# A change to a kernel

A Trainium2 kernel in raw Bass. Each change is traced through the code before it is run; then its result is given, and at the end why.

## The inputs

From the reference program:

~~~python
D_MODEL = 1024
BATCH = 1
SEQ = 256
DEPTH = 1
MEM_LEN = 256
HEAD_DIM = 64
MIX_WIDTH = D_MODEL
DA_WIDTH = MIX_WIDTH // 2
SB_WIDTH = MIX_WIDTH - DA_WIDTH
DA_HEADS = DA_WIDTH // (2 * HEAD_DIM)
DA_V = 2 * HEAD_DIM
SB_HEADS = SB_WIDTH // HEAD_DIM
DA_Q_COLS = DA_HEADS * 2 * HEAD_DIM
DA_K_COLS = DA_HEADS * 2 * HEAD_DIM
DA_V_COLS = DA_HEADS * DA_V
SB_COLS = SB_HEADS * HEAD_DIM
IN_COLS = DA_Q_COLS + DA_K_COLS + DA_V_COLS + 3 * SB_COLS
ROT_DIM = HEAD_DIM // 4
ROPE_THETA = 500000.0
X_HEADS = 4
X_HEAD_DIM = D_MODEL // X_HEADS
D_FF = 4 * D_MODEL
Q_BLOCK = 128
EPS = 1e-6
CHUNK = 64
MLA_HEADS = 8
MLA_Q_RANK = 384
MLA_KV_RANK = 256
MLA_NOPE = 64
MLA_ROPE = 32
MLA_V = 64
MLA_QK = MLA_NOPE + MLA_ROPE
ROPE_THETA_2 = 10000.0
RWKV_HEADS = 8
RWKV_HEAD = 64
RWKV_DIM = RWKV_HEADS * RWKV_HEAD
W_LORA = 64
A_LORA = 64
G_LORA = 128
LN_X_EPS = 64e-5
MIX_WIDTH_2 = MLA_HEADS * MLA_V + RWKV_DIM
MLA_COLS = MLA_Q_RANK + MLA_KV_RANK + MLA_ROPE
PEER_HEADS = 8
def setup_inputs(seed=0):
    out = dict(first_inputs(seed))
    for name, value in second_inputs(seed + 1).items():
        if name != "x":
            out[name + "_2"] = value
    return out
def setup_inputs(seed=0):
    import zlib
    import numpy as np
    out = dict(_drawn_inputs(seed))
    spreads = {}
    factors = {'g_subln': 2.806,
     'g_cross': 7.766,
     'g_mem': 6.357,
     'g_cq_2': 5.359,
     'g_qnorm_2': 5.255,
     'g_knorm_2': 5.545,
     'g_attn_out_2': 24.994,
     'ln_x_w_2': 51.645,
     'ln_x_b_2': 55.638,
     'g_ffn_2': 18.121,
     'r_k_2': 3.914}
    for name, (base, spread) in spreads.items():
        noise = np.random.default_rng([zlib.crc32(name.encode()), seed]).standard_normal(out[name].shape)
        drawn = base * np.exp(spread * noise) if base else spread * noise
        out[name] = __import__('jax').numpy.asarray(drawn.astype(out[name].dtype))
    for name, factor in factors.items():
        out[name] = (out[name] * factor).astype(out[name].dtype)
    return out
~~~

## The kernel

This version passes the check below. Parts that the changes do not touch are left out, as marked.

~~~python
import math
from collections import deque
from contextlib import ExitStack
import numpy as np
import concourse.bass as bass
from concourse import mybir
F32 = mybir.dt.float32
F32R = mybir.dt.float32r
BF16 = mybir.dt.bfloat16
I32 = mybir.dt.int32
U32 = mybir.dt.uint32
ALU = mybir.AluOpType
ACT = mybir.ActivationFunctionType
AX = mybir.AxisListType.X
NRAW, NSP = 4, 3
ORDER = [("w_in_a", 16, 1024, 1), ("w_in_t", 8, 1024, 1), ("w_xk", 8, 1024, 1), ("w_xv", 8, 1024, 1), ("w_out", 8, 1024, 1),
         ("w_xq", 8, 1024, 1), ("w_xo", 8, 1024, 1), ("w_up", 32, 1024, 1), ("w_down", 32, 1024, 1), ("w_mla", 8, 672, 1),
         ("w_rwkv_0", 4, 1024, 1), ("w_uq", 3, 768, 1), ("w_ukv", 2, 1024, 1), ("w_rwkv_1", 6, 1024, 1), ("w_rwkv_2", 4, 1024, 1), ("w_lora", 1, 1024, 0), ("w_o", 8, 1024, 1),
         ("w_pq", 16, 1024, 1), ("sub_keys", 2, 1024, 0), ("eu", 128, 1024, 1), ("ev", 128, 1024, 1)]
ON_POOL = ("w_xk", "w_xv", "w_rwkv_0", "w_rwkv_1", "w_rwkv_2", "eu", "ev")
NEG = -1e30
class Op:
    def __init__(self, eng):
        self.eng, self.sem, self.val, self.need, self.dma = eng, None, 0, False, False
class Queues:
    def __init__(self):
        self.q = {e: [] for e in ("pe", "dve", "act", "pool", "sp")}
# ... lines 28 to 42 left out
    def dma(self, eng, out, in_, sem, val, *waits):
        op = self.add(eng, lambda e: e.dma_start(out, in_), *waits)
        op.sem, op.val, op.dma = sem, val, True
        return op
    def number(self, sems):
        for eng, q in self.q.items():
            n = 0
            for op, _, _ in q:
                if op.need and not op.dma:
                    n += 1
                    op.sem, op.val = sems[eng], n
# ... lines 54 to 72 left out
SIZE = {F32: 4, F32R: 4, I32: 4, U32: 4, BF16: 2}
class Mem:
    def __init__(self, nc, at, end):
        self.nc, self.at, self.end = nc, at, end
    def sub(self):
        return Mem(self.nc, self.at, self.end)
    def __call__(self, name, shape, dt=F32):
        t = self.nc.alloc_sbuf_tensor_at(name, shape, dt, offset=self.at)
        self.at += int(np.prod(shape[1:])) * SIZE[dt]
        self.at = (self.at + 31) // 32 * 32
        assert self.at <= self.end, (name, self.at, self.end)
        return t
def bc(ap, axis, n):
    u = ap.unsqueeze(axis)
    shape = list(u.shape)
    shape[axis] = n
    return u.to_broadcast(shape)
def constants():
    p = np.arange(128)[:, None]
    f = np.arange(128)[None, :]
    one = lambda m: m.astype(np.float32)
    add = lambda m: np.where(m, 0.0, NEG).astype(np.float32)
    c = {"ident": one(p == f), "iota": np.broadcast_to(np.arange(128, dtype=np.float32), (128, 128)),
         "iota16": np.broadcast_to(np.arange(16, dtype=np.float32), (128, 16))}
    d = {}
    z = np.zeros((128, 128), np.float32)
    d["maskA"] = np.concatenate([z, add(f <= p)], 1)
    d["maskM"] = np.concatenate([z, add(f // 64 <= p // 64)], 1)
    d["maskS"] = one(p < f)
    d["negtri"] = -one(p >= f)
    d["negones"] = -np.ones((128, 128), np.float32)
    d["blk"] = one(p // 64 == f // 64)
    d["hsel"] = one(p // 64 == np.arange(2)[None, :])
# ... lines 106 to 113 left out
    d["rst"] = np.broadcast_to(one(np.arange(256)[None, :] % 64 != 0), (128, 256))
    f1 = np.float32(500000.0) ** (-np.arange(0, 16, 2, dtype=np.float32) / np.float32(16))
    f2 = np.float32(10000.0) ** (-np.arange(16, dtype=np.float32) / np.float32(16))
    d["invf"] = np.broadcast_to(np.concatenate([f1, f2]).astype(np.float32), (128, 24))
    return c, d
def offsets(d):
    off, n = {}, 0
    for k, v in d.items():
        off[k] = (n, n + v.shape[1])
        n += v.shape[1]
    return off, n
def build(nc, T, poff, outs, stop=99):
    coff, ncc = offsets(constants()[0])
    doff, ncd = offsets(constants()[1])
    npar = max(b for _, b in poff.values())
    Q = Queues()
    ctx = ExitStack()
    with ctx:
        sems = {e: ctx.enter_context(nc.semaphore("s_" + e)) for e in Q.q}
        base = (nc.sbuf_base + 31) // 32 * 32
        fence = ctx.enter_context(nc.sbuf_tensor("fence", [128, (nc.sbuf_bytes_remaining - 64) // 4], F32))
        P = Mem(nc, base, nc.sbuf_base // 32 * 32)
        def sbuf(m, name, shape, dt=F32):
            return m(name, shape, dt)
        def PE(fn, *w): return Q.add("pe", fn, *w)
        def V(fn, *w): return Q.add("dve", fn, *w)
        def A(fn, *w): return Q.add("act", fn, *w)
        def G(fn, *w): return Q.add("pool", fn, *w)
        nload = [0]
        def load(eng, out, in_, *w):
            nload[0] += 1
            return Q.dma(eng, out, in_, ctx.enter_context(nc.semaphore(f"ld{nload[0]}")), 16, *w)
# ... lines 146 to 148 left out
        for i in range(8):
            b = Bank()
            b.t = ctx.enter_context(nc.psum_tensor(f"ps{i}", [128, 512], F32))
            b.rel = []
            banks.append(b)
        def bank(): return banks.popleft()
        def free(b, *ops):
            b.rel = list(ops)
            banks.append(b)
        raw = sbuf(P, "raw", [128, NRAW, 1024])
        spl = sbuf(P, "spl", [128, NSP, 2, 1024], F32R)
        rsem = [ctx.enter_context(nc.semaphore(f"raw{i}")) for i in range(NRAW)]
# ... lines 161 to 165 left out
        def issue(i):
            nm, j, n, _ = pieces[i]
            t_dma[i] = Q.dma("sp", raw[:, i % NRAW, 0:n], T[nm][j], rsem[i % NRAW], 16 * (i // NRAW + 1), rawfree.get(i - NRAW))
        def raw_done(i, op):
            rawfree[i] = op
            if i + NRAW < len(pieces):
                issue(i + NRAW)
        def split(i):
# ... lines 174 to 184 left out
            f = G if nm in ON_POOL else V
            b = f(lambda e: e.tensor_tensor(l, r, h.bitcast(F32), ALU.subtract), a, w)
            last_in_slot[s_] = i
            t_hl[i] = (a, b)
            raw_done(i, b)
        def ahead():
            while state["split"] < len(pieces) and state["split"] <= state["use"] + NSP - 1:
                i = state["split"]
                if i not in t_dma:
                    break
                if pieces[i][3]:
                    before = last_in_slot.get(nsplit[0] % NSP)
                    if before is not None and before not in wfree:
                        break
                split(i)
                state["split"] += 1
        def wnext(nm, j):
            i = state["use"]
            assert pieces[i][:2] == (nm, j), (pieces[i], nm, j)
            ahead()
            assert state["split"] > i
            state["use"] += 1
            n = pieces[i][2]
            if not pieces[i][3]:
                return raw[:, i % NRAW, 0:n], None, t_dma[i], i
            return spl[:, slot_of[i], 0, 0:n], spl[:, slot_of[i], 1, 0:n], t_hl[i], i
        def wdone(i, op):
            wfree[i] = op
            if not pieces[i][3]:
                raw_done(i, op)
            ahead()
        cst = sbuf(P, "cst", [128, ncc])
        par = sbuf(P, "par", [128, npar])
        hA_at = P.at
        hA = sbuf(P, "hA", [128, 2, 1024])
        x_at = P.at
        xhl = sbuf(P, "xhl", [128, 2, 8, 256], F32R)
        xT = (xhl[:, 0, :, :], xhl[:, 1, :, :])
        stats = sbuf(P, "stats", [128, 96])
        neghalf = sbuf(P, "neghalf", [128, 1])
        S_AD = P.sub()
        dst = sbuf(S_AD, "dst", [128, ncd])
        rows = sbuf(S_AD, "rows", [128, 2496])
        hx = sbuf(S_AD, "hx", [128, 2, 2, 1024])
        hB, xn = hx[:, 0, :, :], hx[:, 1, :, :]
        junk = sbuf(S_AD, "junk", [128, 1024])
        pos = sbuf(S_AD, "pos", [128, 4], I32)
        def C(k): return cst[:, coff[k][0]:coff[k][1]]
        def D(k): return dst[:, doff[k][0]:doff[k][1]]
        def par_(k): return par[:, poff[k][0]:poff[k][1]]
        ident = C("ident")
        t_half = G(lambda e: e.memset(neghalf[:, :], -0.5))
        x_r = T["x"].rearrange("(t p) d -> p t d", p=128)
        t_x = load("act", hA[:, :, :], x_r)
        t_c = load("act", cst[:, :], T["cst"])
        t_par = load("act", par[:, :], T["par"])
        t_pos = load("act", pos[:, :], T["pos"])
        t_d = load("act", dst[:, :], T["dst"])
        t_rows = load("act", rows[:, :], T["rows"])
        for i in range(NRAW):
            issue(i)
        nstat = [0]
        def stat():
            nstat[0] += 1
            return stats[:, nstat[0] - 1:nstat[0]]
        def mm(out, l, r, st, sp, *w):
            return PE(lambda e: e.matmul(out, l, r, start=st, stop=sp), *w)
        def tp(out, in_, *w):
            n = in_.shape[0]
            return PE(lambda e: e.transpose(out, in_, ident[0:n, 0:n]), t_c, *w)
        def vts(out, a, s1, s2, o0, o1, *w):
            return V(lambda e: e.tensor_scalar(out, a, s1, s2, o0, o1), *w)
        def vts1(out, a, s1, o0, *w):
            return V(lambda e: e.tensor_scalar(out, a, s1, None, o0), *w)
        def rsqrt(out, a, *w):
            h = neghalf[:, 0:1].to_broadcast(list(a.shape)) if len(a.shape) == 2 else bc(neghalf[:, 0:1], 1, a.shape[1]).to_broadcast(list(a.shape))
            return G(lambda e: e.tensor_tensor(out, a, h, ALU.pow), t_half, *w)
        def vtt(out, a, b, op, *w):
            return V(lambda e: e.tensor_tensor(out, a, b, op), *w)
        def vstt(out, a, s, b, o0, o1, *w):
            return V(lambda e: e.scalar_tensor_tensor(out, a, s, b, o0, o1), *w)
        def vcopy(out, a, *w):
            return V(lambda e: e.tensor_copy(out, a), *w)
        def vred(out, a, op, *w):
            return V(lambda e: e.tensor_reduce(out, a, AX, op), *w)
        def act(out, a, f, *w, scale=1.0, bias=0.0, acc=None):
            return A(lambda e: e.activation(out, a, f, bias=bias, scale=scale, accum_out=acc), *w)
        def acopy(out, a, *w):
            return A(lambda e: e.activation(out, a, ACT.Copy), *w)
        flip = [0]
        def copy(out, a, *w):
            flip[0] ^= 1
            return (vcopy if flip[0] else acopy)(out, a, *w)
        t_junk = [None]
        def rstd(src, n, w):
            s, s2 = stat(), stat()
            a = act(junk[:, 0:src.shape[1]], src, ACT.Square, w, t_junk[0], acc=s)
            t_junk[0] = a
            v = vts(s2, s, 1.0 / n, 1e-6, ALU.mult, ALU.add, a)
            return s2, rsqrt(s2, s2, v)
        def norm(src, out, w):
            r = []
            for tb in range(2):
                s, v = rstd(src[tb], src[tb].shape[1], w[tb])
                r.append(vts1(out[tb], src[tb], s, ALU.mult, v, w[tb]))
            return r
        def to_T(src, out, nk, g, w, w2=None):
            toks = []
            for j in range(0, nk, 2):
                b = bank()
                n = min(2, nk - j)
                for k in range(n):
                    for tb in range(2):
                        last = tp(b.t[:, k * 256 + tb * 128:k * 256 + tb * 128 + 128],
                                  src[tb][:, (j + k) * 128:(j + k + 1) * 128], b.rel, w[tb])
                hl = []
                for k in range(n):
                    o = tuple(t[:, j + k, :] for t in out)
                    i = b.t[:, k * 256:(k + 1) * 256]
                    s = g[j + k] if g is not None else None
                    h, l = o
                    if s is None:
                        hl.append((acopy(h, i, last, w2), lambda a_, h=h, l=l, i=i: vtt(l, i, h.bitcast(F32), ALU.subtract, a_, w2)))
                    else:
                        hl.append((act(h, i, ACT.Copy, last, t_par, w2, scale=s),
                                   lambda a_, h=h, l=l, i=i, s=s: vstt(l, i, s, h.bitcast(F32), ALU.mult, ALU.subtract, a_, w2)))
                fin_ = hl[-1][0]
                for a_, f in hl:
                    op = f([a_, fin_])
                    toks.append([a_, op])
                free(b, op)
            return toks
        def to_T32(src, out, nk, w):
            toks = []
            for j in range(0, nk, 2):
                b = bank()
                for k in range(2):
                    for tb in range(2):
                        last = tp(b.t[:, k * 256 + tb * 128:k * 256 + tb * 128 + 128],
                                  src[tb][:, (j + k) * 128:(j + k + 1) * 128], b.rel, w[tb])
                op = copy(out[:, j:j + 2, :], b.t[:, :].rearrange("p (a b) -> p a b", a=2), last)
                free(b, op)
                toks += [op, op]
            return toks
        def gcols(k):
            return [par[:, c:c + 1] for c in range(*poff[k])]
        def evac_hl(out, a, last, *w):
            h, l = out
            x = acopy(h, a, last, *w)
            return [x, vtt(l, a, h.bitcast(F32), ALU.subtract, x, last, *w)]
        def mm3(out, l, r, st, sp, *w):
            mm(out, l[0], r[0], st, False, *w)
            mm(out, l[0], r[1], False, False, *w)
            return mm(out, l[1], r[0], False, sp, *w)
        def proj512(inT, w, W, g):
            b = [bank(), bank()]
            for j in range(4):
                wh, wl, tk, i = wnext(W, g * 4 + j)
                for k in range(2):
                    for tb in range(2):
                        cs = slice(k * 512, k * 512 + 512)
                        x = tuple(t[:, 2 * j + k, tb * 128:tb * 128 + 128] for t in inT)
                        last = mm3(b[tb].t[:, :], x, (wh[:, cs], wl[:, cs]), j + k == 0, 2 * j + k == 7,
                                   tk, w[2 * j + k], b[tb].rel if j + k == 0 else None)
                wdone(i, last)
            return b, last
        def projT(inT, w, W, n, evac):
            for j in range(0, n, 2):
                b = bank()
                c = min(2, n - j)
                for q in range(c):
                    wh, wl, tk, i = wnext(W, j + q)
                    for k in range(8):
                        cs = slice(k * 128, k * 128 + 128)
                        last = mm3(b.t[:, q * 256:q * 256 + 256], (wh[:, cs], wl[:, cs]), tuple(t[:, k, :] for t in inT),
                                   k == 0, k == 7, tk, w[k], b.rel)
                    wdone(i, last)
                free(b, evac(b, j, c, last))
# ... lines 363 to 374 left out
                    for tb, q, k in steps:
                        wh, wl, tk, i = p[q]
                        cs = slice(k * 512, k * 512 + 512)
                        kt = 2 * js[q] + k
                        b = bs[tb][g]
                        x = tuple(t[:, kt % 4, tb * 128:tb * 128 + 128] for t in inT[kt // 4]) if between else \
                            tuple(t[:, kt, tb * 128:tb * 128 + 128] for t in inT)
                        last[tb] = mm3(b.t[:, :], x, (wh[:, cs], wl[:, cs]), n + q + k == 0, n == 1 and q + k == 2,
                                       tk, w[kt], b.rel if n == 0 else None)
                        if n == 1 and q + k == 2:
                            op = vtt(out[:, tb, g * 512:g * 512 + 512], b.t[:, :], base[:, tb, g * 512:g * 512 + 512], ALU.add, last[tb], wb)
                            free(b, op)
                            r[tb].append(op)
                        if (tb, q, k) in ((1, 0, 1), (1, 1, 1)):
                            wdone(i, last[1])
            return r
        def softmax(S, n, w, M, L):
            v = vred(M, S, ALU.max, w)
            yield
            v = vts1(M, M, -1.0, ALU.mult, v)
            yield
            a = [act(S[:, h, :], S[:, h, :], ACT.Exp, v, bias=M[:, h:h + 1], acc=L[:, h:h + 1]) for h in range(n)]
            return a, a
        def run(g):
            while True:
                try:
                    next(g)
                except StopIteration as e:
                    return e.value
        trig = sbuf(S_AD, "trig", [128, 2, 2, 24])
        ang = sbuf(S_AD, "ang", [128, 2, 2, 24])
        kq = sbuf(S_AD, "kq", [128, 2, 2, 24])
        posf = sbuf(S_AD, "posf", [128, 4])
        v = vcopy(posf[:, :], pos[:, :], t_pos)
        last = None
        for tr in range(2):
            for tb in range(2):
                for bl, lo, hi in ((0, 0, 8), (1, 8, 24)):
                    last = vts1(ang[:, tr, tb, lo:hi], D("invf")[:, lo:hi], posf[:, 2 * bl + tb:2 * bl + tb + 1],
                                ALU.mult, v, t_d)
        v = last
        two_pi = 2 * math.pi
        C1 = 6.28125
        C2 = float(np.float32(round((two_pi - C1) * 2 ** 20) / 2 ** 20))
        C3 = float(np.float32(two_pi - C1 - C2))
        MAGIC = 12582912.0
        vs_ = []
        for tr in range(2):
            vs_.append(vts(kq[:, tr, :, :], ang[:, tr, :, :], 1.0 / two_pi, 0.25 * tr, ALU.mult, ALU.add, v))
        v = vts1(kq[:, :, :, :], kq[:, :, :, :], MAGIC, ALU.add, vs_)
        v = vts1(kq[:, :, :, :], kq[:, :, :, :], MAGIC, ALU.subtract, v)
        fl = lambda t: t[:, :, :, :].rearrange("p a b c -> p (a b c)")
        for cc in (C1, C2, C3):
            v = vstt(fl(ang), fl(kq), -cc, fl(ang), ALU.mult, ALU.add, v)
        v = vts1(ang[:, 1, :, :], ang[:, 1, :, :], math.pi / 2, ALU.add, v)
        v = vts(fl(ang), fl(ang), 3.1415925, -3.1415925, ALU.min, ALU.max, v)
        t_trig = act(fl(trig), fl(ang), ACT.Sin, v)
        t_tmp = [None]
        def rope(x1, x2, cos, sin, tmp, w):
            n = x1.shape[1]
            c, s = bc(cos, 1, n), bc(sin, 1, n)
            a = vtt(tmp[0], x1, c, ALU.mult, w, t_trig, t_tmp[0])
            a = vtt(tmp[1], x2, s, ALU.mult, w)
            b = vtt(tmp[2], x2, c, ALU.mult, w)
            b = vtt(tmp[3], x1, s, ALU.mult, w)
            a = vtt(x1, tmp[0], tmp[1], ALU.subtract, a, b)
            t_tmp[0] = vtt(x2, tmp[2], tmp[3], ALU.add, b)
            return [a, t_tmp[0]]
        lam = sbuf(S_AD, "lam", [128, 8])
        lj = sbuf(S_AD, "lj", [128, 128])
        rl = lambda i: rows[:, 2240 + 64 * i:2304 + 64 * i]
        v1 = vtt(lj[:, 0:64], rl(0), rl(1), ALU.mult, t_rows)
        v2 = vtt(lj[:, 64:128], rl(2), rl(3), ALU.mult, t_rows)
        v = vred(lam[:, 0:2], lj[:, :].rearrange("p (a b) -> p a b", a=2), ALU.add, v1, v2)
        a = act(lam[:, 2:4], lam[:, 0:2], ACT.Exp, v)
        v = vtt(lam[:, 4:5], lam[:, 3:4], lam[:, 2:3], ALU.subtract, a)
        t_lam = vts1(lam[:, 5:6], lam[:, 4:5], -(0.8 - 0.6 * math.exp(0.0)), ALU.add, v)
        nlam = lam[:, 5:6]
        tbs = lambda t: [t[:, tb, :] for tb in range(2)]
        S = S_AD.sub()
        qk = sbuf(S, "qk", [128, 2, 1024])
        qkT = sbuf(S, "qkT", [128, 8, 256])
        va = sbuf(S, "va", [128, 2, 512])
        vs = sbuf(S, "vs", [128, 2, 512])
        sT = sbuf(S, "sT", [128, 8, 256])
        yhl = sbuf(S, "yhl", [128, 2, 8, 256], F32R)
        yT = (yhl[:, 0, :, :], yhl[:, 1, :, :])
        kmT = sbuf(S, "kmT", [128, 8, 256])
        vm = sbuf(S, "vm", [128, 2, 1024])
        S2 = S.sub()
        P0 = sbuf(S2, "P0", [128, 8, 128])
        P1 = qk[:, :, :].rearrange("p t n -> p (t n)").rearrange("p (a b) -> p a b", b=256)
        rt = P0[:, :, :].rearrange("p a b -> p (a b)").rearrange("p (i n d) -> p i n d", i=4, n=16)
        qkf = qkT[:, :, :].rearrange("p a b -> p (a b)").rearrange("p (a b) -> p a b", b=128)
        W1T, W0T = qkf[:, 0:8, :], qkf[:, 8:12, :]
        zs = sbuf(S2, "zs", [128, 3072])
        ez = sbuf(S2, "ez", [128, 3072])
        mlr = sbuf(S2, "mlr", [128, 2, 3, 8])
        xn4 = xn.rearrange("p t n -> p (t n)").rearrange("p (i t n) -> p i t n", i=2, t=2)
        od, osq = xn4[:, 0, :, :], xn4[:, 1, :, :]
        ost = sbuf(S2, "ost", [128, 2, 8])
        R = {}
        t_mem = load("act", hB[:, :, :], T["mem"].rearrange("(t p) d -> p t d", p=128))
        n_x = norm(tbs(hA), tbs(xn), [t_x, t_x])
        w_xT = to_T(tbs(xn), xT, 8, gcols("g_mix"), n_x)
        n_m = norm(tbs(hB), tbs(xn), [[t_mem, w_xT[-1]], [t_mem, w_xT[-1]]])
        t_qk = [[], []]
        for g in range(2):
            b, last = proj512(xT, w_xT, "w_in_a", g)
            for tb in range(2):
                op = copy(qk[:, tb, g * 512:g * 512 + 512], b[tb].t[:, :], last)
                free(b[tb], op)
                t_qk[tb].append(op)
        t_rope = []
        for tb in range(2):
            xv = qk[:, tb, :].rearrange("p (n d) -> p n d", d=64)
            t_rope.append(rope(xv[:, :, 0:8], xv[:, :, 8:16], trig[:, 1, tb, 0:8], trig[:, 0, tb, 0:8],
                               [rt[:, i, :, 0:8] for i in range(4)], t_qk[tb]))
        t_v = {}
        for g, dstt, nm in ((2, va, "va"), (3, vs, "vs")):
            b, last = proj512(xT, w_xT, "w_in_a", g)
            t_v[nm] = []
            for tb in range(2):
                op = copy(dstt[:, tb, :], b[tb].t[:, :], last)
                free(b[tb], op)
                t_v[nm].append(op)
        t_sT = [None] * 8
        def ev_sT(b, j, c, last):
            op = copy(sT[:, j:j + c, :], b.t[:, 0:c * 256].rearrange("p (a b) -> p a b", a=c), last)
            for q in range(c):
                t_sT[j + q] = op
            return op
        projT(xT, w_xT, "w_in_t", 8, ev_sT)
        def memory():
            w_mT = to_T(tbs(xn), yT, 8, gcols("g_mem"), n_m)
            R["nm"] = w_mT[-1]
            yield
            t_kmT = [None] * 8
            for j in range(0, 8, 2):
                b = bank()
                for q in range(2):
                    wh, wl, tk, i = wnext("w_xk", j + q)
                    for k in range(8):
                        cs = slice(k * 128, k * 128 + 128)
# ... lines 519 to 548 left out
        def seg(kb, r):
            return slice(r * 1024, r * 1024 + 1024) if kb == 0 else slice(2048 + r * 512, 2560 + r * 512)
        t_z = []
        for r in range(2):
            for hp in range(2):
                b = bank()
                for q in range(2):
                    i = hp * 2 + q
                    last = mm(b.t[:, q * 256:q * 256 + 256], sT[64 * r:64 * r + 64, 4 + i, 0:128],
                              sT[64 * r:64 * r + 64, i, :], True, True, b.rel, t_sT[i], t_sT[4 + i])
                op = vts1(zs[:, r * 1024 + hp * 512:r * 1024 + hp * 512 + 512], b.t[:, :], 0.125, ALU.mult, last)
                free(b, op)
                t_z.append(op)
            b = bank()
            for i in range(4):
                last = mm(b.t[:, i * 128:i * 128 + 128], sT[64 * r:64 * r + 64, 4 + i, 128:256],
                          sT[64 * r:64 * r + 64, i, 128:256], True, True, b.rel)
            op = vts1(zs[:, seg(1, r)], b.t[:, :], 0.125, ALU.mult, last)
            free(b, op)
            t_z.append(op)
        t_qkT = to_T32(tbs(qk), qkT, 8, t_rope)
        t_s1, t_s0 = [], []
        for c in range(2):
            rs = slice(64 * c, 64 * c + 64)
            for hp in range(2):
                b = bank()
                for q in range(2):
                    h = hp * 2 + q
                    last = mm(b.t[:, q * 256:q * 256 + 256], qkT[rs, h, 128:256], qkT[rs, 4 + h, :], True, True,
                              b.rel, t_qkT[h], t_qkT[4 + h])
                op = vstt(P1[:, c * 4 + hp * 2:c * 4 + hp * 2 + 2, :], b.t[:, :].rearrange("p (a b) -> p a b", a=2),
                          0.125, bc(D("maskA"), 1, 2), ALU.mult, ALU.add, last, t_d)
                free(b, op)
                t_s1.append(op)
            b = bank()
            for h in range(4):
                last = mm(b.t[:, h * 128:h * 128 + 128], qkT[rs, h, 0:128], qkT[rs, 4 + h, 0:128], True, True, b.rel)
            op = vstt(P0[:, c * 4:c * 4 + 4, :], b.t[:, :].rearrange("p (a b) -> p a b", a=4),
                      0.125, bc(D("maskA")[:, 128:256], 1, 4), ALU.mult, ALU.add, last)
            free(b, op)
            t_s0.append(op)
        def stick():
            a = act(ez[:, :], zs[:, :], ACT.Abs, t_z)
            yield
            a = act(ez[:, :], ez[:, :], ACT.Exp, a, scale=-1.0)
            yield
            a = act(ez[:, :], ez[:, :], ACT.Ln, a, bias=1.0)
            yield
            v = vstt(ez[:, :], zs[:, :], 0.0, ez[:, :], ALU.max, ALU.add, a)
            def diag(t, kb):
                if kb == 0:
                    return t[:, 0:2048].rearrange("p (h q) -> p h q", q=256)[:, :, 0:128]
                return t[:, 2048:3072].rearrange("p (h q) -> p h q", q=128)
            yield
            t_sp = [vtt(diag(ez, kb), diag(ez, kb), bc(D("maskS"), 1, 8), ALU.mult, v, t_d) for kb in range(2)]
            yield
            t_e = []
# ... lines 606 to 622 left out
            yield
            a = act(zs[:, :], zs[:, :], ACT.Exp, t_e)
            yield
            t_a = [vtt(diag(zs, kb), diag(zs, kb), bc(D("maskS"), 1, 8), ALU.mult, a) for kb in range(2)]
# ... lines 627 to 642 left out
        def differential():
            t_w = []
            for qb, Pq, w in ((0, P0, t_s0), (1, P1, t_s1)):
# ... lines 646 to 648 left out
                v = V(lambda e, qb=qb: e.reciprocal(mlr[:, qb, 2, :], mlr[:, qb, 1, :]), v)
                v = vts1(mlr[:, qb, 2, 4:8], mlr[:, qb, 2, 4:8], nlam, ALU.mult, v, t_lam)
                v = vtt(Pq[:, :, :], Pq[:, :, :], bc(mlr[:, qb, 2, :], 2, k), ALU.mult, v)
                yield
# ... lines 653 to 671 left out
            for qb in range(2):
                b = bank()
                for h in range(4):
# ... lines 675 to 677 left out
                    else:
                        mm(b.t[:, hs], W1T[:, h * 2, :], va[:, 0, hs], True, False, b.rel, t_wT, t_v["va"])
                        last = mm(b.t[:, hs], W1T[:, h * 2 + 1, :], va[:, 1, hs], False, True)
                v = vcopy(od[:, qb, :], b.t[:, :], last)
                free(b, v)
                v4 = lambda t: t[:, qb, :].rearrange("p (a b) -> p a b", a=4)
                yield
                q = vtt(osq[:, qb, :], od[:, qb, :], od[:, qb, :], ALU.mult, v)
                q = vred(ost[:, qb, 0:4], v4(osq), ALU.add, q)
                q = vts(ost[:, qb, 4:8], ost[:, qb, 0:4], 1.0 / 128, 1e-6, ALU.mult, ALU.add, q)
                q = rsqrt(ost[:, qb, 4:8], ost[:, qb, 4:8], q)
                q = vts1(ost[:, qb, 4:8], ost[:, qb, 4:8], 1.0 - (0.8 - 0.6 * math.exp(0.0)), ALU.mult, q)
                t_on.append(vtt(v4(od), v4(od), bc(ost[:, qb, 4:8], 2, 128), ALU.mult, q))
            R["on"] = t_on
# ... lines 692 to 702 left out
        t_on = R["on"]
        t_yT[0:4] = to_T(tbs(od), yT, 4, gcols("g_subln") * 4, t_on, R["km"])
        t_h1 = residual(hB, hA, yT, t_yT, "w_out", t_x, ((2, 3), (0, 1)))
        if stop == 1:
            return finish(nc, Q, sems, ctx, outs, hB, t_h1, load)
        SB = S.sub()
        PX = sbuf(SB, "PX", [128, 2, 4, 256])
        PXT = sbuf(SB, "PXT", [128, 2, 4, 256])
        mx = sbuf(SB, "mx", [128, 2, 3, 4])
        t_kmT, t_vm = R["kmT"], R["vm"]
        n_h = norm(tbs(hB), tbs(xn), t_h1)
        w_xT = to_T(tbs(xn), xT, 8, gcols("g_cross"), n_h)
        t_sT = [None] * 8
        projT(xT, w_xT, "w_xq", 8, ev_sT)
        t_pT = []
        t_p = []
        for tb in range(2):
            ts = slice(tb * 128, tb * 128 + 128)
            v = []
            for hp in range(2):
# ... lines 723 to 728 left out
                m = mx[:, tb, 0, 2 * hp:2 * hp + 2]
                op = vred(m, b.t[:, :].rearrange("p (a b) -> p a b", a=2), ALU.max, last)
                op = vts1(m, m, -1.0 / 16, ALU.mult, op)
                for q in range(2):
                    h = hp * 2 + q
                    v.append(act(PX[:, tb, h, :], b.t[:, q * 256:q * 256 + 256], ACT.Exp, op, last, scale=1.0 / 16,
                                 bias=mx[:, tb, 0, h:h + 1], acc=mx[:, tb, 1, h:h + 1]))
                free(b, v[-1])
            v = V(lambda e, tb=tb: e.reciprocal(mx[:, tb, 2, :], mx[:, tb, 1, :]), v)
            t_p.append(vtt(PX[:, tb, :, :], PX[:, tb, :, :], bc(mx[:, tb, 2, :], 2, 256), ALU.mult, v))
        for tb in range(2):
# ... lines 740 to 747 left out
        for j in range(4):
# ... lines 749 to 756 left out
            t_oT += [op, op]
        t_h2 = residual(hA, hB, yT, t_oT, "w_xo", t_h1)
        if stop == 2:
            return finish(nc, Q, sems, ctx, outs, hA, t_h2, load)
        SC = S_AD.sub()
        ahl = sbuf(SC, "ahl", [128, 2, 32, 256], F32R)
        ar = sbuf(SC, "ar", [128, 2, 2, 256])
        as_ = sbuf(SC, "as_", [128, 2, 2, 256])
        n_h = norm(tbs(hA), tbs(xn), t_h2)
        w_xT = to_T(tbs(xn), xT, 8, gcols("g_mlp"), n_h)
        t_aT = [None] * 32
        def ev_up(b, j, c, last):
            u = j // 2 % 2
            w = t_aT[j - 4] if j >= 4 else None
            a = act(ar[:, u, :, :], b.t[:, :].rearrange("p (a b) -> p a b", a=2), ACT.Relu, last, w)
            v = vtt(as_[:, u, :, :], ar[:, u, :, :], ar[:, u, :, :], ALU.mult, a, w)
            h, l = (ahl[:, q, j:j + 2, :] for q in range(2))
            c_ = acopy(h, as_[:, u, :, :], v)
            t_aT[j] = t_aT[j + 1] = [c_, vtt(l, as_[:, u, :, :], h.bitcast(F32), ALU.subtract, c_)]
            return a
        projT(xT, w_xT, "w_up", 32, ev_up)
        bb = [bank() for _ in range(4)]
        for k0 in (*range(30), 30):
# ... lines 780 to 793 left out
        for tb in range(2):
            for g in range(2):
                gs = slice(g * 512, g * 512 + 512)
                op = vtt(hB[:, tb, gs], bb[tb * 2 + g].t[:, :], hA[:, tb, gs], ALU.add, last[tb])
                free(bb[tb * 2 + g], op)
                t_h3[tb].append(op)
        t_x2 = []
        for tb in range(2):
            s, v = rstd(hB[:, tb, :], 1024, t_h3[tb])
            t_x2.append(vstt(hA[:, tb, :], hB[:, tb, :], s, rows[:, 0:1024], ALU.mult, ALU.mult, v, t_rows))
        if stop == 3:
            return finish(nc, Q, sems, ctx, outs, hA, t_x2, load)
        SD = S_AD.sub()
        n_h = norm(tbs(hA), tbs(xn), t_x2)
        w_xT = to_T(tbs(xn), xT, 8, gcols("g_mix_2"), n_h)
        yA = sbuf(SD, "yA", [128, 2, 512])
        pR = sbuf(SD, "pR", [128, 14, 257])
        SR = SD.sub()
# ... lines 812 to 820 left out
        SM, SH = SD.sub(), SR.sub()
# ... lines 822 to 825 left out
        QK = sbuf(SH, "QK", [128, 2, 2, 8, 96])
# ... lines 827 to 847 left out
        for tb in range(2):
# ... lines 849 to 885 left out
        for tb in range(2):
# ... lines 887 to 900 left out
        for tb in range(2):
# ... lines 902 to 1014 left out
        SI = SR.sub()
# ... lines 1016 to 1021 left out
        def step():
            next(values, None)
# ... lines 1024 to 1031 left out
        def mix(f0, f1):
            v = vtt(pm[:, f0:f1, :], pR[:, f0:f1, 0:256], pR[:, f0:f1, 1:257], ALU.subtract, t_pR[f0:f1], t_mz, t_low)
            for i in range(f0, f1):
                t_pm[i] = vstt(pm[:, i, :], pm[:, i, :], mu[i], pR[:, i, 1:257], ALU.mult, ALU.add, v)
# ... lines 1036 to 1082 left out
        for tb in range(2):
# ... lines 1084 to 1115 left out
        GB = hx[:, :, :, :].rearrange("p i t n -> p (i t n)").rearrange("p (n d) -> p n d", d=256)
        GK = prep[:, 0:4, :, :].rearrange("p a b c -> p (a b) c")
        xm = Mem(nc, x_at, P.end)
        ysq, TAT, nU = xm("ysq", [128, 16, 64]), xm("TAT", [128, 4, 256]), xm("nU", [128, 2, 512])
        Y = sbuf(SI, "rwY", [128, 16, 128])
# ... lines 1121 to 1148 left out
        for tb in range(2):
# ... lines 1150 to 1174 left out
        def quads(j, lt, rt, *w):
            bs = [bank(), bank()]
            for q in range(8):
                for c, hs in enumerate(halves):
                    last = mm(bs[c].t[hs, q * 64:q * 64 + 64], lt(c, hs, 8 * j + q), rt(hs, 8 * j + q), True, True, bs[c].rel, *w)
            return bs, last
# ... lines 1181 to 1242 left out
        ST = pRf[:, 2048:3328].rearrange("p (c i d) -> p c i d", c=5, i=4)
# ... lines 1244 to 1335 left out
        def second_half():
            t_yT.extend(to_T([yB[:, tb, :] for tb in range(2)], yhB, 4, None, t_yb, t_end_y))
# ... lines 1338 to 1342 left out
        w_xT = to_T(tbs(xn), xT, 8, gcols("g_ffn"), n_n, t_x3)
        bo = [bank() for _ in range(4)]
        for tb in range(2):
# ... lines 1346 to 1349 left out
        SE = P.sub()
# ... lines 1351 to 1354 left out
        SO = Mem(nc, hA_at, x_at)
# ... lines 1356 to 1358 left out
        GE = sbuf(SE, "GE", [128, 128, 256])
        ST_ = Mem(nc, ge_at + 65536, ge_at + 131072)
# ... lines 1361 to 1375 left out
        def ev_q(b, j, c, last):
            op = copy(qP[:, j:j + 2, :], b.t[:, :].rearrange("p (a b) -> p a b", a=2), last, t_dead)
            t_qP.append(op)
            return op
# ... lines 1380 to 1396 left out
        def top16(n, src, src2, m, xi, w):
            a = [V(lambda e, i=i: e.max(m[:, i, 0:8], src(i)), w) for i in range(n)]
            b1 = [V(lambda e, i=i: e.max_index(xi[:, i, 0:8], m[:, i, 0:8], src(i)), a[i]) for i in range(n)]
            c1 = [V(lambda e, i=i: e.match_replace(src2(i), m[:, i, 0:8], src(i), -3.0e38), a[i]) for i in range(n)]
            d1 = [V(lambda e, i=i: e.max(m[:, i, 8:16], src2(i)), c1[i]) for i in range(n)]
            e1 = [V(lambda e, i=i: e.max_index(xi[:, i, 8:16], m[:, i, 8:16], src2(i)), d1[i]) for i in range(n)]
            return [e1[-1], b1[-1], d1[-1]]
# ... lines 1404 to 1438 left out
        def scores(c):
            wh, wl, tk, i = wnext("eu", c)
            b = bank()
            for k in range(8):
                cs = slice(k * 128, k * 128 + 128)
                last = mm3(b.t[:, 0:256], (wh[:, cs], wl[:, cs]), tuple(t[:, k, :] for t in xT), k == 0, k == 7, tk, b.rel, w_xT[k])
            wdone(i, last)
            t_ge[c] = act(GE[:, c, :], b.t[:, 0:256], ACT.Gelu, last, t_dead, t_end[0] if c >= 64 else None)
            free(b, t_ge[c])
# ... lines 1448 to 1473 left out
        def weight(c):
            h, l = Wr[:, c % 2, 0, :], Wr[:, c % 2, 1, :]
            a = acopy(h, GE[:, c, :], t_G[c // 64], t_O.get(c - 2), t_dead)
            t_Wd[c] = [a, vtt(l, GE[:, c, :], h.bitcast(F32), ALU.subtract, a, t_G[c // 64], t_O.get(c - 2), t_dead)]
        def apply(c):
            wh, wl, tk, i = wnext("ev", c)
            for tb in range(2):
                for g in range(2):
                    cs = slice(g * 512, g * 512 + 512)
                    x = tuple(Wr[:, c % 2, q, tb * 128:tb * 128 + 128] for q in range(2))
                    last = mm3(bo[tb * 2 + g].t[:, :], x, (wh[:, cs], wl[:, cs]), False, c == 127, tk, t_Wd[c])
            wdone(i, last)
            t_O[c] = last
# ... lines 1487 to 1525 left out
        for tb in range(2):
# ... lines 1527 to 1529 left out
        return finish(nc, Q, sems, ctx, outs, o, fin, load)
def finish(nc, Q, sems, ctx, out, src, toks, load):
    o = out.rearrange("b (t p) d -> p (b t) d", p=128)
    d = load("sp", o, src[:, :, :] if len(src.shape) == 3 else src, toks)
# ... lines 1534 to 1537 left out
    def _(e):
        Q.emit("pe", e)
    @block.vector
    def _(e):
        Q.emit("dve", e)
    @block.scalar
    def _(e):
        Q.emit("act", e)
    @block.gpsimd
    def _(e):
        Q.emit("pool", e)
    @block.sync
    def _(e):
        Q.emit("sp", e)
def layout(inputs):
    I = {k: np.asarray(v) for k, v in inputs.items()}
    c, d = constants()
    def w_t(W):
        K, N = W.shape
        return np.ascontiguousarray(W.reshape(K // 128, 128, N // 128, 128).transpose(2, 1, 0, 3)).reshape(N // 128, 128, K)
    def w_g(W):
        N = W.shape[1]
        return np.ascontiguousarray(W.reshape(4, 2, 128, N // 512, 512).transpose(3, 0, 2, 1, 4)).reshape(-1, 128, 1024)
    def w_k(W):
        return np.ascontiguousarray(W.reshape(-1, 128, W.shape[1]))
    def cols(v):
        return v.reshape(-1, 128).T
    def row(v):
        return np.broadcast_to(v.reshape(1, -1), (128, v.size))
# ... lines 1567 to 1574 left out
    rows = np.concatenate([row(I[k]) for k in ("g_final", "ln_x_w_2", "ln_x_b_2", "g_qnorm_2", "g_knorm_2", "lambda_q1",
                                                "lambda_k1", "lambda_q2", "lambda_k2")], 1)
    rw = w_t(w2[:, 672:2464])
    T = {
# ... lines 1579 to 1593 left out
def kernel(**inputs):
# ... lines 1595 to 1598 left out
    T, poff = layout(inputs)
    arrays, args = {}, {}
    for name, a in T.items():
        arrays[f"in_{name}"] = a
        args[name] = nc.dram_tensor(f"in_{name}", a.shape, _mybir.dt.from_np(a.dtype), kind="ExternalInput").ap()
    out = nc.dram_tensor("out_0", (1, 256, 1024), _mybir.dt.from_np(np.dtype("float32")), kind="ExternalOutput").ap()
# ... lines 1605 to 1607 left out
STOP = 99
~~~

## The check

Each version is built for the chip and then run in the instruction-level simulator with its race detector on. The run must end, and the outputs must be finite and agree with the reference within bounds. A version can fail by a data race, a semaphore race, a deadlock, NaN or inf, wrong values, a read of memory that it has not written, or a refusal by the build. The simulator fills memory that was never written with NaN and refuses most reads of bytes that still belong to an earlier tile.

## Change 1, to the kernel above

~~~diff
--- before.py
+++ after.py
@@ -235,12 +235,9 @@
         ident = C("ident")
         t_half = G(lambda e: e.memset(neghalf[:, :], -0.5))
         x_r = T["x"].rearrange("(t p) d -> p t d", p=128)
-        t_x = load("act", hA[:, :, :], x_r)
+        t_x = [load("act", hA[:, tb, :], x_r[:, tb, :]) for tb in range(2)]
         t_c = load("act", cst[:, :], T["cst"])
         t_par = load("act", par[:, :], T["par"])
-        t_pos = load("act", pos[:, :], T["pos"])
-        t_d = load("act", dst[:, :], T["dst"])
-        t_rows = load("act", rows[:, :], T["rows"])
         for i in range(NRAW):
             issue(i)
         nstat = [0]
@@ -405,51 +402,20 @@
         ang = sbuf(S_AD, "ang", [128, 2, 2, 24])
         kq = sbuf(S_AD, "kq", [128, 2, 2, 24])
         posf = sbuf(S_AD, "posf", [128, 4])
-        v = vcopy(posf[:, :], pos[:, :], t_pos)
-        last = None
-        for tr in range(2):
-            for tb in range(2):
-                for bl, lo, hi in ((0, 0, 8), (1, 8, 24)):
-                    last = vts1(ang[:, tr, tb, lo:hi], D("invf")[:, lo:hi], posf[:, 2 * bl + tb:2 * bl + tb + 1],
-                                ALU.mult, v, t_d)
-        v = last
-        two_pi = 2 * math.pi
-        C1 = 6.28125
-        C2 = float(np.float32(round((two_pi - C1) * 2 ** 20) / 2 ** 20))
-        C3 = float(np.float32(two_pi - C1 - C2))
-        MAGIC = 12582912.0
-        vs_ = []
-        for tr in range(2):
-            vs_.append(vts(kq[:, tr, :, :], ang[:, tr, :, :], 1.0 / two_pi, 0.25 * tr, ALU.mult, ALU.add, v))
-        v = vts1(kq[:, :, :, :], kq[:, :, :, :], MAGIC, ALU.add, vs_)
-        v = vts1(kq[:, :, :, :], kq[:, :, :, :], MAGIC, ALU.subtract, v)
-        fl = lambda t: t[:, :, :, :].rearrange("p a b c -> p (a b c)")
-        for cc in (C1, C2, C3):
-            v = vstt(fl(ang), fl(kq), -cc, fl(ang), ALU.mult, ALU.add, v)
-        v = vts1(ang[:, 1, :, :], ang[:, 1, :, :], math.pi / 2, ALU.add, v)
-        v = vts(fl(ang), fl(ang), 3.1415925, -3.1415925, ALU.min, ALU.max, v)
-        t_trig = act(fl(trig), fl(ang), ACT.Sin, v)
+        lam = sbuf(S_AD, "lam", [128, 8])
+        lj = sbuf(S_AD, "lj", [128, 128])
+        R = {}
         t_tmp = [None]
         def rope(x1, x2, cos, sin, tmp, w):
             n = x1.shape[1]
             c, s = bc(cos, 1, n), bc(sin, 1, n)
-            a = vtt(tmp[0], x1, c, ALU.mult, w, t_trig, t_tmp[0])
+            a = vtt(tmp[0], x1, c, ALU.mult, w, R["trig"], t_tmp[0])
             a = vtt(tmp[1], x2, s, ALU.mult, w)
             b = vtt(tmp[2], x2, c, ALU.mult, w)
             b = vtt(tmp[3], x1, s, ALU.mult, w)
             a = vtt(x1, tmp[0], tmp[1], ALU.subtract, a, b)
             t_tmp[0] = vtt(x2, tmp[2], tmp[3], ALU.add, b)
             return [a, t_tmp[0]]
-        lam = sbuf(S_AD, "lam", [128, 8])
-        lj = sbuf(S_AD, "lj", [128, 128])
-        rl = lambda i: rows[:, 2240 + 64 * i:2304 + 64 * i]
-        v1 = vtt(lj[:, 0:64], rl(0), rl(1), ALU.mult, t_rows)
-        v2 = vtt(lj[:, 64:128], rl(2), rl(3), ALU.mult, t_rows)
-        v = vred(lam[:, 0:2], lj[:, :].rearrange("p (a b) -> p a b", a=2), ALU.add, v1, v2)
-        a = act(lam[:, 2:4], lam[:, 0:2], ACT.Exp, v)
-        v = vtt(lam[:, 4:5], lam[:, 3:4], lam[:, 2:3], ALU.subtract, a)
-        t_lam = vts1(lam[:, 5:6], lam[:, 4:5], -(0.8 - 0.6 * math.exp(0.0)), ALU.add, v)
-        nlam = lam[:, 5:6]
         tbs = lambda t: [t[:, tb, :] for tb in range(2)]
         S = S_AD.sub()
         qk = sbuf(S, "qk", [128, 2, 1024])
@@ -473,11 +439,47 @@
         xn4 = xn.rearrange("p t n -> p (t n)").rearrange("p (i t n) -> p i t n", i=2, t=2)
         od, osq = xn4[:, 0, :, :], xn4[:, 1, :, :]
         ost = sbuf(S2, "ost", [128, 2, 8])
-        R = {}
+        n_x = norm(tbs(hA), tbs(xn), t_x)
+        ahead()
+        w_xT = to_T(tbs(xn), xT, 8, gcols("g_mix"), n_x)
+        t_pos = load("act", pos[:, :], T["pos"])
+        t_d = load("act", dst[:, :], T["dst"])
+        t_rows = load("act", rows[:, :], T["rows"])
         t_mem = load("act", hB[:, :, :], T["mem"].rearrange("(t p) d -> p t d", p=128))
-        n_x = norm(tbs(hA), tbs(xn), [t_x, t_x])
-        w_xT = to_T(tbs(xn), xT, 8, gcols("g_mix"), n_x)
-        n_m = norm(tbs(hB), tbs(xn), [[t_mem, w_xT[-1]], [t_mem, w_xT[-1]]])
+        def tables():
+            v = vcopy(posf[:, :], pos[:, :], t_pos)
+            last = None
+            for tr in range(2):
+                for tb in range(2):
+                    for bl, lo, hi in ((0, 0, 8), (1, 8, 24)):
+                        last = vts1(ang[:, tr, tb, lo:hi], D("invf")[:, lo:hi], posf[:, 2 * bl + tb:2 * bl + tb + 1],
+                                    ALU.mult, v, t_d)
+            v = last
+            two_pi = 2 * math.pi
+            C1 = 6.28125
+            C2 = float(np.float32(round((two_pi - C1) * 2 ** 20) / 2 ** 20))
+            C3 = float(np.float32(two_pi - C1 - C2))
+            MAGIC = 12582912.0
+            vs_ = []
+            for tr in range(2):
+                vs_.append(vts(kq[:, tr, :, :], ang[:, tr, :, :], 1.0 / two_pi, 0.25 * tr, ALU.mult, ALU.add, v))
+            v = vts1(kq[:, :, :, :], kq[:, :, :, :], MAGIC, ALU.add, vs_)
+            v = vts1(kq[:, :, :, :], kq[:, :, :, :], MAGIC, ALU.subtract, v)
+            fl = lambda t: t[:, :, :, :].rearrange("p a b c -> p (a b c)")
+            for cc in (C1, C2, C3):
+                v = vstt(fl(ang), fl(kq), -cc, fl(ang), ALU.mult, ALU.add, v)
+            v = vts1(ang[:, 1, :, :], ang[:, 1, :, :], math.pi / 2, ALU.add, v)
+            v = vts(fl(ang), fl(ang), 3.1415925, -3.1415925, ALU.min, ALU.max, v)
+            t_trig = act(fl(trig), fl(ang), ACT.Sin, v)
+            rl = lambda i: rows[:, 2240 + 64 * i:2304 + 64 * i]
+            v1 = vtt(lj[:, 0:64], rl(0), rl(1), ALU.mult, t_rows)
+            v2 = vtt(lj[:, 64:128], rl(2), rl(3), ALU.mult, t_rows)
+            v = vred(lam[:, 0:2], lj[:, :].rearrange("p (a b) -> p a b", a=2), ALU.add, v1, v2)
+            a = act(lam[:, 2:4], lam[:, 0:2], ACT.Exp, v)
+            v = vtt(lam[:, 4:5], lam[:, 3:4], lam[:, 2:3], ALU.subtract, a)
+            t_lam = vts1(lam[:, 5:6], lam[:, 4:5], -(0.8 - 0.6 * math.exp(0.0)), ALU.add, v)
+            nlam = lam[:, 5:6]
+            return t_trig, t_lam, nlam
         t_qk = [[], []]
         for g in range(2):
             b, last = proj512(xT, w_xT, "w_in_a", g)
@@ -485,6 +487,10 @@
                 op = copy(qk[:, tb, g * 512:g * 512 + 512], b[tb].t[:, :], last)
                 free(b[tb], op)
                 t_qk[tb].append(op)
+            if g == 0:
+                t_trig, t_lam, nlam = tables()
+                R["trig"] = t_trig
+                n_m = norm(tbs(hB), tbs(xn), [[t_mem, w_xT[-1]], [t_mem, w_xT[-1]]])
         t_rope = []
         for tb in range(2):
             xv = qk[:, tb, :].rearrange("p (n d) -> p n d", d=64)
~~~

### Trace

1. The diff, hunk by hunk.
- Hunk 1: `t_x` becomes a list of two loads, `hA[:, tb, :]` from `x_r[:, tb, :]`, each with its own `ld` semaphore. The loads of `pos`, `dst` and `rows` leave this place.
- Hunk 2: the trig chain and the lambda chain are removed here. `lam` and `lj` are allocated before `rope`, `R = {}` moves up, and `rope` waits on `R["trig"]`.
- Hunk 3: `norm` of `hA` takes `t_x`, `ahead()` is added, and the loads of `pos`, `dst`, `rows` and `mem` follow `to_T`. `tables()` holds the removed chains.
- Hunk 4: after `g == 0` of `proj512`, `tables()` runs, `R["trig"]` is set, and the `norm` of `hB` into `xn` runs.

2. The split load. `norm` uses `w[tb]`, so block 0 waits on `t_x[0]` and block 1 on `t_x[1]`. Each DMA has source shape [128, 1024] and is waited on at 16 on its own semaphore. The later use is `residual(hB, hA, yT, t_yT, "w_out", t_x, ...)`, which hands it on as `wb`. Printed lines already pass lists as waits, nested ones too (`[[t_mem, w_xT[-1]], ...]`, where `w_xT[-1]` is `[a_, op]`). `Queues.add` is left out. One semaphore is added.

3. SBUF addresses. The allocation order from `S_AD` is still trig, ang, kq, posf, lam, lj, all before `S = S_AD.sub()`. No address moves.

4. Names. `R = {}` is assigned once, ahead of `rope`, and `R["trig"]` is set before the first `rope` call. `t_trig`, `t_lam` and `nlam` stay locals of `build`, bound before `differential` runs. `t_d`, `t_rows` and `t_pos` are bound before `tables()` is called. The names `fl`, `rl` and `MAGIC` are now local to `tables`. No printed line outside uses them, and the left-out lines are not guessed at.

5. The added `ahead()`. With `use = 0` and `NSP = 3` it splits pieces 0, 1 and 2 into slots 0, 1 and 2, then stops at `split = 3 > 2`. Each `raw_done(i, b)` issues piece `i + 4` on SP behind `rawfree[i]`, with `rsem` value 32. The first `wnext` made the same three splits before; they now sit ahead of `to_T` in the queues. They depend on the SP loads at value 16, and `w_in_a` is not in `ON_POOL`. SP waits only on DVE subtracts that need earlier pieces, so no cycle forms. The head of `split` is left out.

6. The moved loads on the ACT queue. They carry no waits, and `pos`, `dst`, `rows` and `hB` have no earlier user. `junk` and `xn` are separate bytes. The first readers wait as follows:
- `vcopy(posf, pos, t_pos)` waits on `t_pos`.
- The `ang` products wait on `v, t_d`.
- `v1` and `v2` wait on `t_rows`.
- `rstd` of `hB` and its `vts1` wait on `t_mem`.

All four DMAs are issued on ACT before any instruction that waits for them.

7. Inside `tables()` the chain is the old one line for line, and `ang`, `kq`, `lj` and `lam` have no other writer. The eight `ang` products are covered by a wait on `last`, a counter value on the DVE semaphore. The Trainium skill, in "PSUM — Partial Sum Buffer", states that the ScalarE and VectorE queues are strict FIFO and that an engine-attached update fires on completion.

8. Deadlock around hunk 4.
- DVE order: `qk` copy for tb 0, trig chain, lambda chain (waits on ACT `Exp`), then the norm.
- ACT order: `qk` copy for tb 1, `Sin` (waits on the DVE clamp), `Exp` (waits on `vred`), then two `Square`.
- Pool runs `rsqrt` after the DVE `vts`.

Every wait names an op created earlier in program order, and each queue keeps that order, so no cycle exists. The splits made by `wdone` at `g == 0` precede `tables()`, so PE can begin `g == 1`.

9. The moved `norm` writes `xn`, which the `to_T` transposes read. `w_xT[-1]` is the ACT copy and DVE subtract of the last bank (j = 6, k = 1), the copy waiting on `last`, the final transpose, and the subtract on the copy. The Trainium skill, in "TensorE: Matmul & The Clock Gate", states that matmuls start and end in program order. All reads of `xn` are therefore done. `proj512` reads `xT`, not `xn`. The reader in `memory()` waits on `n_m`, which is bound by then. `junk` stays chained through `t_junk`.

10. Which waits were implied by the old position? `rope` writes `tmp[0]` after `w, R["trig"], t_tmp[0]`. The next three products read `s` and `c` with only `w`, but they follow the waiting instruction on the DVE FIFO, so they start after `Sin` has completed. `Sin` itself waited on a chain that began at `t_pos` and `t_d`. Later DVE readers of `dst`, such as the `maskA[:, 128:256]` add that names no `t_d`, come after `tables()` on DVE, where `t_d` was waited on. Later DVE readers of `rows` follow `v1` likewise. Readers on PE of `negtri` or `blk` lie in left-out lines, and they come after the `t_z` and `t_qkT` stages, which depend on DVE work queued behind `tables()`.

11. Does anything now run before `tables()` that relied on it? Between the first `norm` and hunk 4 stand, besides the four loads of step 6, `to_T`, the splits, `proj512` for g = 0 and two copies. They read `xn`, `ident` (wait `t_c` in `tp`), `par`, `raw`, `spl` and `xT`. For `par`, the ACT copy names `t_par`, and the DVE `vstt(l, i, s, ...)` waits on `a_`, which had waited on `t_par`. `neghalf` is covered by `t_half`. None but those loads touches `dst`, `rows`, `pos`, `trig` or `lam`.

12. PSUM and the `copy` toggle. The bank sequence is unchanged: `to_T` takes banks 0 to 3, g = 0 takes 4 and 5, and g = 1 takes 6 and 7. `norm` and `tables` take none. The `flip` sequence is unchanged, since `tables` calls `vcopy` directly. `stat()` hands out the same columns: 0 to 3 for x and 4 to 7 for mem. Operands and engines are the old ones.

13. Weighing. No fault was found in the printed lines. The riskiest moved access is the write of `xn` by the second `norm`, closed by `[t_mem, w_xT[-1]]`. Next is the read of `trig` in `rope`, closed by `R["trig"]`. The remaining risk lies in the left-out lines (`add`, the head of `residual`, a later use of `fl` or `rl`). The forecast is that the version passes.

Verdict before the run: it passes the check (chance of passing: 88 in 100).

### Result

The version passed the check.

## Why change 1 passed

A near version failed with a data race:

~~~text
RaceCondition: Single-core race (core 0)
WRITE(posf_78) without proper synchronization with prior op WRITE(qk_63) which is DVE instruction #20, but this WRITE is only synchronized with DVE instructions through #16.
Prior Instruction I-11754 : DVE TensorCopy out=[dt.float32@qk_63_set:[[2048, 128], [1, 512]]] in=[dt.float32@ps4_set:[[512, 128], [1, 512]]]  update:S[s_dve]++1
Current Instruction I-11756 : DVE TensorCopy wait:S[ld5]>=16 out=[dt.float32@posf_78_set:[[4, 128], [1, 4]]] in=[dt.int32@pos_61_set:[[4, 128], [1, 4]]]  update:S[s_dve]++1
~~~

From that version to this one:

~~~diff
--- before.py
+++ after.py
@@ -400,4 +400,9 @@
                     return e.value
         trig = sbuf(S_AD, "trig", [128, 2, 2, 24])
+        ang = sbuf(S_AD, "ang", [128, 2, 2, 24])
+        kq = sbuf(S_AD, "kq", [128, 2, 2, 24])
+        posf = sbuf(S_AD, "posf", [128, 4])
+        lam = sbuf(S_AD, "lam", [128, 8])
+        lj = sbuf(S_AD, "lj", [128, 128])
         R = {}
         t_tmp = [None]
@@ -442,9 +447,4 @@
         t_rows = load("act", rows[:, :], T["rows"])
         t_mem = load("act", hB[:, :, :], T["mem"].rearrange("(t p) d -> p t d", p=128))
-        ang = sbuf(S_AD, "ang", [128, 2, 2, 24])
-        kq = sbuf(S_AD, "kq", [128, 2, 2, 24])
-        posf = sbuf(S_AD, "posf", [128, 4])
-        lam = sbuf(S_AD, "lam", [128, 8])
-        lj = sbuf(S_AD, "lj", [128, 128])
         def tables():
             v = vcopy(posf[:, :], pos[:, :], t_pos)
~~~

The rule comes from the code: `Mem.sub()` returns `Mem(self.nc, self.at, self.end)`, a copy of the parent's pointer at that moment. `S = S_AD.sub()` starts `qk` at whatever `S_AD.at` then is. Here `ang`, `kq`, `posf`, `lam` and `lj` are allocated before that call, so `qk` lies above them.

The near version allocated them after it, so they began at `qk`'s address. `ang` took bytes 0 to 383 of `qk`, `kq` 384 to 767, `posf` 768 to 783, `lam` 800 to 831 and `lj` 832 to 1343. All of these lie in `qk[:, 0, 0:512]`, bytes 0 to 2047. The message names that pair: I-11754 copies `ps4` into 512 columns of `qk_63`, and I-11756 writes `posf_78` waiting only on `ld5`, the `pos` load. `tables()` now runs right after that copy, so the placement matters. A wait alone would not have saved the near version, since `tables()` would overwrite projection values that `rope` reads later (not run).

The other exposed spot is the moved `norm` writing `xn`. It is held by `[t_mem, w_xT[-1]]`, whose ops wait on the last transpose.

On a chip. No chip run of this version is shown, and a pass in the simulator leaves that open.

The trace in hindsight. Step 3 decided it: the order trig, ang, kq, posf, lam, lj ahead of `S = S_AD.sub()` is exactly what the near version broke. Steps 2, 5 and 10 rested partly on left-out lines (`add`, the head of `residual`, `split`, the PE readers of `negtri` and `blk`), and step 4 left open a later use of `fl` or `rl`. The pass settles these for the simulator: a list `t_x` works as `wb`, the early `ahead()` forms no cycle, and no name is unbound.

To carry over. When a block moves in a kernel with a hand-written bump allocator whose `sub()` copies the current pointer, check that each parent allocation still comes before the `sub()` of any child whose tensors are live at the same time.
